# A change to a kernel

A Trainium2 kernel in Tile for eight cores. Each change is traced through the code before it is run; then its result is given, and at the end why.

## The inputs

From the reference program:

~~~python
D_MODEL = 2048
BATCH = 1
SEQ = 256
DEPTH = 1
HEAD_DIM = 128
ATTN_WIDTH = D_MODEL // 2
N_ATTN_HEADS = ATTN_WIDTH // HEAD_DIM
CONV_WIDTH = D_MODEL - ATTN_WIDTH
CONV_K = 3
IN_WIDTH = 3 * ATTN_WIDTH + 3 * CONV_WIDTH
D_FF = ((8 * D_MODEL // 3 + 255) // 256) * 256
N_MOD = 9
Q_BLOCK = 128
FFN_RES = 0.5
EPS = 1e-6
kernel_name = "hymba_stickbreak_shortconv_macaron_adaln"
_drawn_inputs = setup_float32
def setup_float32(seed: int = 0) -> dict:
    key = jax.random.key(0)
    ks = jax.random.split(key, 13)
    f32 = jnp.float32
    def nrm(k, shape, scale):
        return jax.random.normal(k, shape, f32) * scale
    return {
        "x": nrm(ks[0], (BATCH, SEQ, D_MODEL), 1.0),
        "c": nrm(ks[1], (BATCH, D_MODEL), 1.0),
        "w_ada": nrm(ks[2], (DEPTH, D_MODEL, N_MOD * D_MODEL), 0.5 * D_MODEL ** -0.5),
        "b_ada": nrm(ks[3], (DEPTH, N_MOD * D_MODEL), 0.02),
        "w1_gu": nrm(ks[4], (DEPTH, D_MODEL, 2 * D_FF), D_MODEL ** -0.5),
        "w1_down": nrm(ks[5], (DEPTH, D_FF, D_MODEL), D_FF ** -0.5),
        "w_in": nrm(ks[6], (DEPTH, D_MODEL, IN_WIDTH), D_MODEL ** -0.5),
        "q_norm_w": 1.0 + nrm(ks[7], (DEPTH, HEAD_DIM), 0.02),
        "k_norm_w": 1.0 + nrm(ks[8], (DEPTH, HEAD_DIM), 0.02),
        "conv_w": nrm(ks[9], (DEPTH, CONV_K, CONV_WIDTH), CONV_K ** -0.5),
        "w_out": nrm(ks[10], (DEPTH, D_MODEL, D_MODEL), D_MODEL ** -0.5),
        "w2_gu": nrm(ks[11], (DEPTH, D_MODEL, 2 * D_FF), D_MODEL ** -0.5),
        "w2_down": nrm(ks[12], (DEPTH, D_FF, D_MODEL), D_FF ** -0.5),
    }
def setup_float32(seed=0):
    import zlib
    import numpy as np
    out = dict(_drawn_inputs(seed))
    spreads = {}
    factors = {'q_norm_w': 28.813, 'k_norm_w': 25.244}
    for name, (base, spread) in spreads.items():
        noise = np.random.default_rng([zlib.crc32(name.encode()), seed]).standard_normal(out[name].shape)
        drawn = base * np.exp(spread * noise) if base else spread * noise
        out[name] = __import__('jax').numpy.asarray(drawn.astype(out[name].dtype))
    for name, factor in factors.items():
        out[name] = (out[name] * factor).astype(out[name].dtype)
    return out
def setup_inputs():
    return {k: jnp.asarray(v).astype(jnp.bfloat16) for k, v in setup_float32(0).items()}
~~~

## The kernel

This version passes the check below.

~~~python
from concourse import mybir, bass
BF = mybir.dt.bfloat16
F32 = mybir.dt.float32
ACT = mybir.ActivationFunctionType
ALU = mybir.AluOpType
ET = mybir.EngineType
EPS = 1e-6
D = 2048
FF = 704
QUEUE = 800000
def input_shard_spec():
    ax = ("core_a", "core_b", "hbm")
    return {"w1_down": (None, ax, None), "w2_down": (None, ax, None), "w_in": (None, None, "core_a")}
def kernel(tc, ins, outs):
    nc = tc.nc
    out = outs[0]
    pid = None
    issued = []
    def dma(out, in_):
        i = nc.sync.dma_start(out=out, in_=in_)
        size = max(out.nbytes(), 1 << 15)
        ahead = 0
        for j, n in reversed(issued):
            ahead += n
            if ahead > QUEUE:
                tc.add_manual_dep(i.ins, j.ins.name, mybir.DependencyInfo(mybir.DependencyClass.Sync, mybir.DependencyReason.DATA), reason="load queue")
                break
        issued.append((i, size))
        return i
    v, s, g, pe = nc.vector, nc.scalar, nc.gpsimd, nc.tensor
    with tc.sbuf_pool(name="sb", bufs=1) as sb, tc.psum_pool(name="pp", bufs=8) as pp:
        def ps(cols=512, dt=F32):
            return pp.tile([128, cols], dt, name="ps", tag="ps")
        def T(shape, dt, name, **kw):
            return sb.tile(shape, dt, name=name, **kw)
        r_ss = [T([128, 8, 2], F32, "r_ss0")]
        bufU = [T([128, 2048], BF, f"bufU{h}") for h in range(2)]
        bufP = [T([128, 2048], BF, f"bufP{h}") for h in range(2)]
        bufH = [T([128, 2080 - 16 * h], BF, f"bufH{h}") for h in range(2)]
        view = lambda b, f: b[:, 0:8 * f].rearrange("p (r f) -> p r f", r=8)
        r_h1 = [view(bufU[i], 256) for i in range(2)]
        r_fin = r_h1
        r_a1 = [view(bufP[h], 256) for h in range(2)]
        r_a2 = r_a1
        r_mx = r_a1
        r_h2 = [view(bufH[h], 260 - 2 * h) for h in range(2)]
        r_h3 = r_h2
        r_ss = [r[:] for r in r_ss]
        recvs = r_ss + [b[:] for b in bufU + bufP + bufH]
        w_gu = T([128, 16, 2, FF], BF, "w_gu")
        w_mx = T([128, 16, 128], BF, "w_mx")
        w_dn = T([128, 6, D], BF, "w_dn")
        w_in = T([128, 16, 768], BF, "w_in")
        w_out = T([128, 16, 256], BF, "w_out")
        ada = {}
        ORDER = [1, 0, 2, 4, 3, 5, 7, 6, 8]
        brow = T([128, 256], BF, "brow")
        xin = T([128, 2, 256], BF, "xin")
        cin = T([128, 16], BF, "cin")
        cw = T([128, 2, 3], BF, "cw")
        sel = T([128, 8], F32, "sel")
        isat = T([128, 1], F32, "isat")
        qkw = T([128, 2], BF, "qkw")
        def load_ada(k):
            m = ORDER[k]
            ada[k] = T([128, 16, 256], BF, f"ada{k}", tag=f"ada{k % 3}")
            for a in range(4):
                dma(out=ada[k][:, 4 * a:4 * a + 4, :], in_=ins["w_ada"][0].rearrange("(p k) n -> p k n", k=16)[:, 4 * a:4 * a + 4, bass.ds(pid * 256 + D * m, 256)])
        def load_gu(w):
            wv = w_gu[:].rearrange("p (r i) h f -> p i r h f", i=2)
            gv = w.rearrange("(r i p) n -> p i r n", p=128, i=2)
            for i in range(2):
                for q in range(4):
                    for hf in range(2):
                        if small:
                            small.pop(0)()
                        dma(out=wv[:, i, 2 * q:2 * q + 2, hf, :], in_=gv[:, i, 2 * q:2 * q + 2, bass.ds(pid * FF + 5632 * hf, FF)])
        def mix_gu():
            for q in range(2):
                for hf in range(2):
                    v.tensor_copy(w_mx[:, 8 * q:8 * q + 8, 64 * hf:64 * hf + 64], w_gu[:, 8 * q:8 * q + 8, hf, 640:704])
        def load_dn(w, c0=0):
            for c in range(c0, 5):
                for e in range(2):
                    dma(out=w_dn[:, c, 1024 * e:1024 * e + 1024], in_=w[128 * c:128 * c + 128, 1024 * e:1024 * e + 1024])
            dma(out=w_dn[64:128, 5, :], in_=w[640:704, :])
        def load_cw(a):
            dma(out=cw[:, a, :], in_=ins["conv_w"][0].rearrange("k n -> n k")[bass.ds((pid & 3) * 256 + 128 * a, 128), :])
        small = [
            lambda: None,
            lambda: None,
            lambda: None,
            lambda: None,
            lambda: load_cw(0),
            lambda: load_cw(1),
            lambda: dma(out=qkw[:, 0:1], in_=ins["q_norm_w"].rearrange("o n -> n o")),
            lambda: dma(out=qkw[:, 1:2], in_=ins["k_norm_w"].rearrange("o n -> n o")),
            lambda: dma(out=isat[:], in_=sel[:, bass.ds(pid, 1)]),
        ]
        v.memset(brow[:], 0.0)
        v.memset(sel[:, 0:4], 1.0)
        v.memset(sel[:, 4:8], 0.0)
        v.memset(w_dn[0:64, 5, :], 0.0)
        for e in range(2):
            dma(out=w_dn[:, 0, 1024 * e:1024 * e + 1024], in_=ins["w1_down"][0, 0:128, 1024 * e:1024 * e + 1024])
        dma(out=cin[:], in_=ins["c"][0].rearrange("(p k) -> p k", k=16))
        pid = nc.sync.partition_id()
        dma(out=xin[:], in_=ins["x"][0].rearrange("(h p) n -> p h n", p=128)[:, :, bass.ds(pid * 256, 256)])
        load_ada(0)
        dma(out=brow[0:9, :], in_=ins["b_ada"][0].rearrange("(m n) -> m n", m=9)[:, bass.ds(pid * 256, 256)])
        load_ada(1)
        load_gu(ins["w1_gu"][0])
        load_dn(ins["w1_down"][0], 1)
        load_ada(2)
        def load_in():
            inv = ins["w_in"][0].rearrange("(k p) n -> p k n", p=128)
            for ty in range(3):
                for a in range(4):
                    dma(out=w_in[:, 4 * a:4 * a + 4, 256 * ty:256 * ty + 256], in_=inv[:, 4 * a:4 * a + 4, bass.ds((pid & 3) * 256 + 1024 * ty, 256)])
        def load_out():
            for a in range(4):
                dma(out=w_out[:, 4 * a:4 * a + 4, :], in_=ins["w_out"][0].rearrange("(k p) n -> p k n", p=128)[:, 4 * a:4 * a + 4, bass.ds(pid * 256, 256)])
        ident = T([128, 128], BF, "ident")
        identF = T([128, 128], F32, "identF")
        oneD = T([128, 128], BF, "oneD")
        onesF = T([128, 128], F32, "onesF")
        ones1 = T([128, 1], BF, "ones1")
        nhalf = T([128, 4], F32, "nhalf")
        maskM = T([128, 128], BF, "maskM")
        zer = T([128, 257], F32, "zer")
        s.preload_act_table(ACT.Silu)
        g.memset(identF[:], 0.0)
        g.affine_select(out=identF[:], in_=identF[:], compare_op=ALU.not_equal, fill=1.0, base=0, pattern=[[-1, 128]], channel_multiplier=1)
        g.memset(maskM[:], 0.0)
        g.affine_select(out=maskM[:], in_=maskM[:], compare_op=ALU.is_gt, fill=-1e30, base=0, pattern=[[-1, 128]], channel_multiplier=1)
        v.tensor_copy(ident[:], identF[:])
        v.memset(onesF[:], 1.0)
        v.memset(ones1[:], 1.0)
        v.memset(oneD[:], 1.0 / 128)
        v.memset(nhalf[:], -0.5)
        v.memset(zer[:], 0.0)
        v.memset(zer[:, 0:1], 1.0)
        with tc.collective(replica_groups=[list(range(8))], shared_outs=recvs, sems=24) as cc:
            semi = [0]
            def bcast(dst, src, a2a=False):
                sem = cc.sems[semi[0]]
                semi[0] += 1
                kw = dict(rearrange="R p S f -> S p R f") if a2a else dict(repeat="R p f -> S p R f")
                n = cc.remote_dma_broadcast_einops(dst, src[:], remote_sem=sem, **kw)
                return lambda: cc.wait_inc(sem, n, acquire=[dst])
            with tc.manual_schedule(engines={ET.PE, ET.SP, ET.Activation, ET.DVE, ET.Pool}):
                body(nc, tc, ins, out, locals())
def body(nc, tc, ins, out, L):
    v, s, g, pe = nc.vector, nc.scalar, nc.gpsimd, nc.tensor
    T, ps, bcast = L["T"], L["ps"], L["bcast"]
    ident, identF, oneD, onesF, ones1, nhalf, maskM, zer = (L[k] for k in ("ident", "identF", "oneD", "onesF", "ones1", "nhalf", "maskM", "zer"))
    w_gu, w_mx, w_dn, w_in, w_out, ada, ORDER, brow = (L[k] for k in ("w_gu", "w_mx", "w_dn", "w_in", "w_out", "ada", "ORDER", "brow"))
    xin, cin, cw, qkw, isat = (L[k] for k in ("xin", "cin", "cw", "qkw", "isat"))
    r_ss, r_h1, r_a1, r_h2, r_mx, r_h3, r_a2, r_fin = (L[k] for k in ("r_ss", "r_h1", "r_a1", "r_h2", "r_mx", "r_h3", "r_a2", "r_fin"))
    mm = pe.matmul
    load_ada, load_in, load_out, load_gu, load_dn = (L[k] for k in ("load_ada", "load_in", "load_out", "load_gu", "load_dn"))
    mix_gu = L["mix_gu"]
    cact = T([128, 16], BF, "cact")
    s.activation(cact[:], cin[:], ACT.Silu)
    def warm(n):
        p = ps()
        for _ in range(n):
            mm(p[:], lhsT=oneD[:], rhs=oneD[:].unsqueeze(1).to_broadcast([128, 4, 128]), start=True, stop=True)
    mod = {}
    def mods(k):
        m = ORDER[k]
        p = ps(2)
        for i in range(2):
            for kk in range(16):
                mm(p[:, i:i + 1], lhsT=ada[k][:, kk, 128 * i:128 * i + 128], rhs=cact[:, kk:kk + 1], start=(kk == 0), stop=False)
            mm(p[:, i:i + 1], lhsT=brow[:, 128 * i:128 * i + 128], rhs=ident[:, m:m + 1], start=False, stop=True)
        t = T([128, 2], F32, f"mod{m}")
        if m in (1, 4, 7):
            v.tensor_scalar(t[:], p[:], 1.0, None, ALU.add)
        elif m in (2, 8):
            v.tensor_scalar(t[:], p[:], 0.5, None, ALU.mult)
        else:
            v.tensor_copy(t[:], p[:])
        mod[m] = t
    X0 = T([128, 2, 256], F32, "X0", tag="Xa")
    X1 = T([128, 2, 256], F32, "X1")
    pt = ps(512, BF)
    for i in range(2):
        for h in range(2):
            pe.transpose(pt[:, 256 * i + 128 * h:256 * i + 128 * h + 128], xin[:, h, 128 * i:128 * i + 128], ident[:])
    v.tensor_copy(X0[:].rearrange("p i t -> p (i t)"), pt[:])
    def ssq_sq(k, X, halves):
        t0, t1 = 128 * halves[0], 128 * halves[-1] + 128
        sq = T([128, 2, t1 - t0], BF, f"sq{k}", tag="sq", bufs=1)
        s.activation(sq[:], X[:, :, t0:t1], ACT.Square, scale=D ** -0.5)
        return sq
    def ssq_mm(sq, dst, split=False):
        n = sq.shape[-1] // 128
        p = ps(2)
        for a in range(n):
            for i in range(2):
                mm(p[:, a:a + 1], lhsT=sq[:, i, 128 * a:128 * a + 128], rhs=ones1[:], start=(i == 0), stop=(i == 1))
        if split:
            v.tensor_scalar(dst[:, 0:1], p[:, 0:1], EPS / 8, None, ALU.add)
            v.scalar_tensor_tensor(dst[:, 1:2], p[:, 0:1], EPS / 8, dst[:, 0:1], ALU.add, ALU.subtract)
        else:
            v.tensor_scalar(dst, p[:, 0:n], EPS / 8, None, ALU.add)
    def norm_recv(k, src, split=False):
        n = 1 if split else src.shape[-1]
        ms = T([128, n], F32, f"ms{k}")
        if split:
            v.tensor_reduce(ms[:], src, mybir.AxisListType.XY, ALU.add)
        else:
            v.tensor_reduce(ms[:], src.rearrange("p r n -> p n r"), mybir.AxisListType.X, ALU.add)
        r = T([128, n], F32, f"r{k}")
        g.tensor_tensor(r[:], ms[:], nhalf[:, 0:n], ALU.pow)
        p = ps(256)
        for a in range(n):
            dg = T([128, 128], F32, f"dg{k}_{a}", tag=f"dg{a}")
            v.tensor_scalar(dg[:], identF[:], r[:, a:a + 1], None, ALU.mult)
            mm(p[:, 128 * a:128 * a + 128], lhsT=onesF[:], rhs=dg[:], start=True, stop=True)
        return p
    def norm_bc(k, h):
        p = norm_recv(k, r_h2[h][:, :, 258 - 2 * h:260 - 2 * h], True)
        rs = T([128, 128], F32, f"rs{k}", tag=f"rs{(k - 1) % 2}")
        s.activation(rs[:], p[:, 0:128], ACT.Copy)
        return rs
    def h_send(k, h, X, sc, sh, dst, fill=lambda: None):
        n = 129 - h
        hb = T([128, 2 * n + 2], BF, f"hb{k}", tag=f"hb{h}")
        hv = hb[:, 0:2 * n].rearrange("p (i t) -> p i t", i=2)
        x = X[:, :, 128 * h:128 * h + 128]
        sq = ssq_sq(k, X, [h])
        if h == 0:
            v.tensor_copy(hv[:, :, 128:129], sh[:].rearrange("p (i o) -> p i o", o=1))
        s.activation(hv[:, 0, 0:128], x[:, 0, :], ACT.Copy, scale=sc[:, 0:1])
        v.tensor_scalar(hv[:, 1, 0:128], x[:, 1, :], sc[:, 1:2], None, ALU.mult)
        fill()
        ssq_mm(sq, hb[:, 2 * n:2 * n + 2], True)
        return bcast(dst, hb)
    def hk(buf, h, kc):
        n = 129 - h
        return buf[h][:, kc // 2, n * (kc % 2):n * (kc % 2) + n]
    ss0 = T([128, 2], F32, "ss0")
    ssq_mm(ssq_sq(0, X0, [0, 1]), ss0[:])
    w = bcast(r_ss[0], ss0)
    mods(0)
    load_ada(3)
    w()
    R = norm_recv(0, r_ss[0])
    xr = T([128, 2, 256], F32, "xr", tag="P")
    for i in range(2):
        v.tensor_tensor(xr[:, i, :], X0[:, i, :], R[:], ALU.mult)
    mods(1)
    load_ada(4)
    load_in()
    hb1 = T([128, 2, 256], BF, "hb1")
    s.activation(hb1[:, 0, :], xr[:, 0, :], ACT.Identity, scale=mod[1][:, 0:1], bias=mod[0][:, 0:1])
    v.tensor_scalar(hb1[:, 1, :], xr[:, 1, :], mod[1][:, 1:2], mod[0][:, 1:2], ALU.mult, ALU.add)
    h1w = [bcast(r_h1[i], hb1[:, i, :]) for i in range(2)]
    pg = [ps() for _ in range(6)]
    warm(8)
    for i in range(2):
        h1w[i]()
        for r in range(8):
            kc = 2 * r + i
            rhs = r_h1[i][:, r, :]
            last = kc == 15
            for c in range(5):
                for hf in range(2):
                    mm(pg[c][:, 256 * hf:256 * hf + 256], lhsT=w_gu[:, kc, hf, 128 * c:128 * c + 128], rhs=rhs,
                       start=(kc == 0 and hf == 0), stop=last, skip_group_check=True)
    mix_gu()
    for kc in range(16):
        mm(pg[5][:, 0:256], lhsT=w_mx[:, kc, :], rhs=r_h1[kc % 2][:, kc // 2, :], start=(kc == 0), stop=(kc == 15))
    act = T([128, 6, 256], BF, "act")
    v.memset(act[0:64, 5, :], 0.0)
    def glu(gp, up, dst, lo=0, src_lo=None):
        n = dst.shape[-1]
        sg = T([128, 256], F32, "sg", tag="sg", bufs=2)
        s.activation(sg[lo:128, 0:n], gp, ACT.Silu)
        v.tensor_tensor(dst, sg[lo:128, 0:n], up, ALU.mult)
    for c in range(5):
        glu(pg[c][:, 0:256], pg[c][:, 256:512], act[:, c, :])
    glu(pg[5][0:64, 0:256], pg[5][64:128, 0:256], act[64:128, 5, :], lo=64)
    load_out()
    dsrc = [T([128, 8, 256], BF, f"dsrc{h}") for h in range(2)]
    pq = {}
    def down_q(h, q, blocks=(0, 1, 2, 3)):
        if 0 in blocks:
            pq[h, q] = ps()
        p = pq[h, q]
        for b in blocks:
            kc = 4 * q + b
            for c in range(6):
                mm(p[:, 128 * b:128 * b + 128], lhsT=w_dn[:, c, 128 * kc:128 * kc + 128], rhs=act[:, c, 128 * h:128 * h + 128], start=(c == 0), stop=(c == 5))
        if 3 not in blocks:
            return
        o = dsrc[h][:, 2 * q:2 * q + 2, :].rearrange("p s f -> p (s f)")
        if q % 2:
            s.activation(o, p[:], ACT.Copy)
        else:
            v.tensor_copy(o, p[:])
    def sum8(recv, wait):
        wait()
        p = ps(256)
        for r in range(8):
            mm(p[:], lhsT=ident[:], rhs=recv[:, r, :], start=(r == 0), stop=(r == 7))
        return p
    def resid(X, p, gain, Xp, h):
        for i in range(2):
            v.scalar_tensor_tensor(X[:, i, 128 * h:128 * h + 128], p[:, 128 * i:128 * i + 128], gain[:, i:i + 1], Xp[:, i, 128 * h:128 * h + 128], ALU.mult, ALU.add)
    s.preload_act_table(ACT.Sigmoid)
    h2w, ssw = [None, None], [None, None]
    def mid(h, w):
        p = sum8(r_a1[h], w)
        resid(X1, p, mod[2], X0, h)
    def pay(h, fill=lambda: None):
        h2w[h] = h_send(1 + h, h, X1, mod[4], mod[3], r_h2[h], fill)
    cvg = T([128, 1], F32, "cvg")
    g.tensor_scalar(cvg[:], isat[:], -1.0, 1.0, ALU.mult, ALU.add)
    cwf = T([128, 2, 3], F32, "cwf")
    g.tensor_scalar(cwf[:], cw[:], cvg[:], None, ALU.mult)
    qkf = T([128, 1], F32, "qkf")
    g.tensor_tensor(qkf[:], qkw[:, 0:1], qkw[:, 1:2], ALU.mult)
    g.tensor_scalar(qkf[:], qkf[:], 128 ** -0.5, -1.0, ALU.mult, ALU.add)
    g.tensor_scalar(qkf[:], qkf[:], isat[:], 1.0, ALU.mult, ALU.add)
    cu = T([128, 2, 258], BF, "cu")
    g.memset(cu[:, :, 0:2], 0.0)
    cdiag = T([128, 3, 2, 128], BF, "cdiag")
    for k in range(3):
        for a in range(2):
            v.tensor_scalar(cdiag[:, k, a, :], ident[:], cwf[:, a, k:k + 1], None, ALU.mult)
    kT = T([128, 2, 256], BF, "kT")
    vS = T([128, 2, 256], BF, "vS")
    p_ = T([128, 2, 258], F32, "p_")
    P = T([128, 2, 258], F32, "P")
    shw = T([128, 3, 2], F32, "shw")
    shq = T([128, 2], F32, "shq")
    st = [dict(), dict()]
    def proj(h, slot, blocks=(0, 1)):
        if slot == 0:
            h2w[h]()
        n = 129 - h
        if 0 in blocks:
            st[h][slot] = ps()
        p = st[h][slot]
        for a in blocks:
            for kc in range(16):
                mm(p[:, n * a:n * a + n], lhsT=w_in[:, kc, 256 * slot + 128 * a:256 * slot + 128 * a + 128], rhs=hk(r_h2, h, kc), start=(kc == 0), stop=(kc == 15))
    def ev(h, slot):
        d = st[h]
        n = 129 - h
        pv = d[slot][:, 0:2 * n].rearrange("p (a t) -> p a t", a=2)
        if h == 0:
            v.tensor_copy(shw[:, slot, :].rearrange("p (a o) -> p a o", o=1), pv[:, :, 128:129])
            if slot == 0:
                v.tensor_scalar(shq[:], shw[:, 0, :], qkf[:], None, ALU.mult)
        t = T([128, 2, 128], F32, f"t{h}{slot}", tag=f"t{slot}")
        v.tensor_tensor(t[:], pv[:, :, 0:128], d["R"][:].unsqueeze(1).to_broadcast([128, 2, 128]), ALU.mult)
        if slot == 0:
            qT = T([128, 2, 128], BF, f"qT{h}")
            sq = T([128, 2, 128], BF, f"sqq{h}", tag="sqq")
            for a in range(2):
                s.activation(sq[:, a, :], t[:, a, :], ACT.Square, bias=shw[:, 0, a:a + 1])
            for a in range(2):
                s.activation(qT[:, a, :], t[:, a, :], ACT.Identity, scale=qkf[:], bias=shq[:, a:a + 1])
            d.update(qT=qT, sqq=sq)
        elif slot == 1:
            kk = T([128, 2, 128], F32, f"kk{h}", tag="kk")
            sq = T([128, 2, 128], BF, f"sqk{h}", tag="sqk")
            for a in range(2):
                s.activation(sq[:, a, :], t[:, a, :], ACT.Square, bias=shw[:, 1, a:a + 1])
            for a in range(2):
                v.tensor_scalar(kk[:, a, :], t[:, a, :], shw[:, 1, a:a + 1], None, ALU.add)
            d.update(kk=kk, sqk=sq)
        else:
            vT = T([128, 2, 128], BF, f"vT{h}")
            for a in range(2):
                s.activation(vT[:, a, :], t[:, a, :], ACT.Identity, bias=shw[:, 2, a:a + 1])
            d.update(vT=vT)
            v.tensor_tensor(cu[:, :, 2 + 128 * h:130 + 128 * h], d["kk"][:], vT[:], ALU.mult)
    def qn1(h):
        d = st[h]
        p = ps(4)
        for e, sq in enumerate((d["sqq"], d["sqk"])):
            for a in range(2):
                mm(p[:, 2 * e + a:2 * e + a + 1], lhsT=sq[:, a, :], rhs=oneD[:, 0:1], start=True, stop=True)
        ms = T([128, 4], F32, f"msk{h}")
        v.tensor_scalar(ms[:], p[:, 0:4], EPS, None, ALU.add)
        rq = T([128, 6], F32, f"rq{h}")
        g.tensor_tensor(rq[:, 0:4], ms[:], nhalf[:, 0:4], ALU.pow)
        g.tensor_scalar(rq[:, 4:6], rq[:, 0:2], -1.0, None, ALU.mult)
        d.update(rq=rq)
    def qn2(h):
        d = st[h]
        p = ps(256)
        for a in range(2):
            dg = T([128, 128], F32, f"dgk{h}{a}", tag=f"dg{a}")
            v.tensor_scalar(dg[:], identF[:], d["rq"][:, 2 + a:3 + a], None, ALU.mult)
            mm(p[:, 128 * a:128 * a + 128], lhsT=onesF[:], rhs=dg[:], start=True, stop=True)
        v.tensor_tensor(kT[:, :, 128 * h:128 * h + 128], d["kk"][:], p[:].rearrange("p (a t) -> p a t", a=2), ALU.mult)
    def vtr(h):
        d = st[h]
        p = ps(256, BF)
        for a in range(2):
            pe.transpose(p[:, 128 * a:128 * a + 128], d["vT"][:, a, :], ident[:])
        s.activation(vS[:, :, 128 * h:128 * h + 128], p[:].rearrange("p (a t) -> p a t", a=2), ACT.Copy)
    def zz(h):
        d = st[h]
        N = 128 * (h + 1)
        z = ps()
        sg = T([128, 2, 256], F32, f"sz{h}", tag="sz")
        at = T([128, 2, 256], BF, f"at{h}", tag="at")
        g.memset(p_[:, :, N:N + 1], 0.0)
        for a in range(2):
            mm(z[:, 256 * a + N - 128:256 * a + N], lhsT=ident[:], rhs=maskM[:], start=(a == 0), stop=False, skip_group_check=True)
            mm(z[:, 256 * a:256 * a + N], lhsT=d["qT"][:, a, :], rhs=kT[:, a, 0:N], start=False, stop=True, skip_group_check=True)
        for a in range(2):
            zv = z[:, 256 * a:256 * a + N]
            s.activation(p_[:, a, 0:N], zv, ACT.Sigmoid, scale=d["rq"][:, 4 + a:5 + a])
            s.activation(sg[:, a, 0:N], zv, ACT.Sigmoid, scale=d["rq"][:, a:a + 1])
            v.tensor_tensor_scan(P[:, a, 1:N + 1][:, ::-1], p_[:, a, 1:N + 1][:, ::-1], zer[:, 0:N], 0.0, ALU.mult, ALU.add)
            v.tensor_tensor(at[:, a, 0:N], sg[:, a, 0:N], P[:, a, 1:N + 1], ALU.mult)
        d.update(at=at)
    def conv(h):
        d = st[h]
        p = ps(256)
        for a in range(2):
            for k in range(3):
                mm(p[:, 128 * a:128 * a + 128], lhsT=cdiag[:, k, a, :], rhs=cu[:, a, k + 128 * h:k + 128 + 128 * h], start=(k == 0), stop=(k == 2))
        y = T([128, 256], F32, f"y{h}", tag="y")
        v.tensor_tensor(y[:], p[:], d["qT"][:].rearrange("p a t -> p (a t)"), ALU.mult)
        d.update(y=y)
    def aT(h):
        d = st[h]
        pa = ps(512, BF)
        for a in range(2):
            for b in range(h + 1):
                pe.transpose(pa[:, 256 * a + 128 * b:256 * a + 128 * b + 128], d["at"][:, a, 128 * b:128 * b + 128], ident[:])
        t_ = T([128, 2, 256], BF, f"aT{h}", tag="aT")
        N = 128 * (h + 1)
        pv = pa[:].rearrange("p (a s) -> p a s", a=2)
        s.activation(t_[:, 0, 0:N], pv[:, 0, 0:N], ACT.Copy)
        v.tensor_copy(t_[:, 1, 0:N], pv[:, 1, 0:N])
        d.update(aT=t_)
    def av(h):
        d = st[h]
        po = ps(256)
        for a in range(2):
            for b in range(h + 1):
                mm(po[:, 128 * a:128 * a + 128], lhsT=vS[:, a, 128 * b:128 * b + 128], rhs=d["aT"][:, a, 128 * b:128 * b + 128], start=(b == 0), stop=(b == h))
        ob = T([128, 256], BF, f"ob{h}")
        v.scalar_tensor_tensor(ob[:], po[:], isat[:], d["y"][:], ALU.mult, ALU.add)
        d["w"] = bcast(r_mx[h], ob)
    h3w, ss3 = [None, None], [None, None]
    X2 = T([128, 2, 256], F32, "X2", tag="Xa")
    def outp(h):
        st[h]["w"]()
        p = ps(256)
        for i in range(2):
            for kc in range(16):
                mm(p[:, 128 * i:128 * i + 128], lhsT=w_out[:, kc, 128 * i:128 * i + 128], rhs=r_mx[h][:, kc // 2, 128 * (kc % 2):128 * (kc % 2) + 128], start=(kc == 0), stop=(kc == 15))
        resid(X2, p, mod[5], X1, h)
    def pay3(h, fill=lambda: None):
        h3w[h] = h_send(3 + h, h, X2, mod[7], mod[6], r_h3[h], fill)
    for q in range(4):
        down_q(0, q)
    wA = bcast(r_a1[0], dsrc[0], a2a=True)
    mods(2)
    load_ada(5)
    down_q(1, 0)
    down_q(1, 1)
    mods(3)
    load_ada(6)
    mid(0, wA)
    mods(4)
    load_ada(7)
    load_gu(ins["w2_gu"][0])
    pay(0, lambda: down_q(1, 2, (0, 1)))
    down_q(1, 2, (2, 3))
    down_q(1, 3)
    wB = bcast(r_a1[1], dsrc[1], a2a=True)
    warm(3)
    proj(0, 0)
    st[0]["R"] = norm_bc(1, 0)
    ev(0, 0)
    proj(0, 1)
    ev(0, 1)
    mid(1, wB)
    pay(1, lambda: (qn1(0), proj(0, 2, (0,))))
    proj(0, 2, (1,))
    qn2(0)
    ev(0, 2)
    zz(0)
    vtr(0)
    conv(0)
    warm(3)
    proj(1, 0)
    st[1]["R"] = norm_bc(2, 1)
    aT(0)
    ev(1, 0)
    proj(1, 1, (0,))
    av(0)
    proj(1, 1, (1,))
    ev(1, 1)
    mods(5)
    load_ada(8)
    load_dn(ins["w2_down"][0])
    proj(1, 2, (0,))
    qn1(1)
    proj(1, 2, (1,))
    outp(0)
    qn2(1)
    ev(1, 2)
    mods(6)
    mods(7)
    pay3(0, lambda: vtr(1))
    zz(1)
    s.preload_act_table(ACT.Silu)
    conv(1)
    warm(2)
    aT(1)
    av(1)
    act2 = act
    shg = T([128, 11], F32, "shg")
    late = T([128, 6144], F32, "late", tag="w_in")
    pgs = [None, None]
    rs3 = [None, None]
    def blk(h, j):
        n, per = 129 - h, 3 + h
        return pgs[h][j // per], n * (j % per)
    def up2(h, ki):
        kc = 2 * (ki % 8) + ki // 8
        n = 129 - h
        if ki == 0:
            h3w[h]()
            pgs[h] = [ps() for _ in range(4 - h)]
        for j in range(10):
            p, o = blk(h, j)
            mm(p[:, o:o + n], lhsT=w_gu[:, kc, j % 2, 128 * (j // 2):128 * (j // 2) + 128], rhs=hk(r_h3, h, kc),
               start=(ki == 0 and o == 0), stop=(ki == 15), skip_group_check=True)
    def up2_mix(h):
        n = 129 - h
        p, o = blk(h, 10)
        for kc in range(16):
            mm(p[:, o:o + n], lhsT=w_mx[:, kc, :], rhs=hk(r_h3, h, kc), start=(kc == 0 and o == 0), stop=(kc == 15), skip_group_check=True)
    def glu2(h):
        n, per = 129 - h, 3 + h
        rs = rs3[h]
        tt = late[:, 1536 * h:1536 * h + 1408].rearrange("p (j t) -> p j t", t=128)
        done = 0
        for q in range(4 - h):
            m = min(per, 11 - per * q)
            pv = pgs[h][q][:, 0:n * m].rearrange("p (j t) -> p j t", t=n)
            if h == 0:
                v.tensor_copy(shg[:, per * q:per * q + m].rearrange("p (j o) -> p j o", o=1), pv[:, :, 128:129])
            v.tensor_tensor(tt[:, per * q:per * q + m, :], pv[:, :, 0:128], rs[:].unsqueeze(1).to_broadcast([128, m, 128]), ALU.mult)
            while done < 6 and (2 * done + 1 if done < 5 else 10) < per * q + m:
                c = done
                done += 1
                jg, ju = (2 * c, 2 * c + 1) if c < 5 else (10, 10)
                lo = 0 if c < 5 else 64
                hi = 128 if c < 5 else 64
                sg = T([128, 256], F32, "sg", tag="sg", bufs=2)
                s.activation(sg[lo:128, 0:128], tt[0:hi, jg, :], ACT.Silu, bias=shg[0:hi, jg:jg + 1])
                v.scalar_tensor_tensor(act2[lo:128, c, 128 * h:128 * h + 128], tt[lo:128, ju, :], shg[lo:128, ju:ju + 1], sg[lo:128, 0:128], ALU.add, ALU.mult)
    LAG = 8
    for k in range(16 + LAG):
        if k < 16:
            up2(0, k)
        if k == 1:
            rs3[0] = norm_bc(3, 0)
        if k == 3:
            outp(1)
        if k == 4:
            pay3(1)
        if k >= LAG:
            up2(1, k - LAG)
        if k == 14:
            rs3[1] = norm_bc(4, 1)
        if k == 11:
            mods(8)
            pG = ps(256)
            for i in range(2):
                dg = T([128, 128], F32, f"dgg{i}", tag=f"dg{i}")
                v.tensor_scalar(dg[:], identF[:], mod[8][:, i:i + 1], None, ALU.mult)
                mm(pG[:, 128 * i:128 * i + 128], lhsT=onesF[:], rhs=dg[:], start=True, stop=True)
            G3 = late[:, 3072:3328]
            s.activation(G3, pG[:], ACT.Copy)
            X2t = late[:, 4096:4608].rearrange("p (h f) -> p h f", h=2)
            for h in range(2):
                px = ps(256)
                for i in range(2):
                    mm(px[:, 128 * i:128 * i + 128], lhsT=X2[:, i, 128 * h:128 * h + 128], rhs=identF[:], start=True, stop=True)
                s.activation(X2t[:, h, :], px[:], ACT.Copy)
        if k == 15:
            mix_gu()
            up2_mix(0)
            glu2(0)
    up2_mix(1)
    glu2(1)
    dw = []
    for h in range(2):
        pd = [ps() for _ in range(4)]
        for c in range(6):
            for n in range(4):
                mm(pd[n][:], lhsT=act2[:, c, 128 * h:128 * h + 128], rhs=w_dn[:, c, 512 * n:512 * n + 512], start=(c == 0), stop=(c == 5))
        for n in range(4):
            o = dsrc[h][:, 2 * n:2 * n + 2, :].rearrange("p s f -> p (s f)")
            if n % 2:
                s.activation(o, pd[n][:], ACT.Copy)
            else:
                v.tensor_copy(o, pd[n][:])
        dw.append(bcast(r_a2[h], dsrc[h], a2a=True))
    fw = []
    for h in range(2):
        p = sum8(r_a2[h], dw[h])
        t = late[:, 3328 + 256 * h:3584 + 256 * h]
        v.tensor_tensor(t, p[:], G3, ALU.mult)
        fo = T([128, 256], BF, f"fo{h}")
        v.tensor_tensor(fo[:], t, X2t[:, h, :], ALU.add)
        fw.append(bcast(r_fin[h], fo))
    for h in range(2):
        fw[h]()
        nc.sync.dma_start(out=out[0, 128 * h:128 * h + 128, :], in_=r_fin[h].rearrange("p r f -> p (r f)"))
~~~

## The check

Each version is built for the chip and then run in the instruction-level simulator with its race detector on. The run must end, and the outputs must be finite and agree with the reference within bounds. A version can fail by a data race, a semaphore race, a deadlock, NaN or inf, wrong values, a read of memory that it has not written, or a refusal by the build. The simulator fills memory that was never written with NaN and refuses most reads of bytes that still belong to an earlier tile. Tile gives a tile its slot at its first write; tiles of one tag take their slots in the order in which the code first writes them, while other ready work may be reordered; a deadlock over slots is found when the kernel is built. The race detector takes semaphore waits and drains, with what follows from them, as order. Queue order serves between TensorE's matmuls and transposes, except in the row-tile case below; on another engine it does not order a compute instruction's write after an earlier compute instruction's read, whatever the distance. It also counts as data races, when nothing orders them, two engines on one PSUM bank and 32-partition quadrant, reads included; two matmuls from different row tiles of one tiling mode into one bank and quadrant; and two Pool instructions in which different Q7 cores both read or both write the same 16 partitions, the cores being counted from each operand's start partition. A wait on an engine's compute instruction covers its earlier compute instructions. Most reads of SBUF or PSUM bytes last written under another tensor's name are refused, padding included.

## Change 1, to the kernel above

~~~diff
--- before.py
+++ after.py
@@ -283,7 +283,6 @@
     for c in range(5):
         glu(pg[c][:, 0:256], pg[c][:, 256:512], act[:, c, :])
     glu(pg[5][0:64, 0:256], pg[5][64:128, 0:256], act[64:128, 5, :], lo=64)
-    load_out()
     dsrc = [T([128, 8, 256], BF, f"dsrc{h}") for h in range(2)]
     pq = {}
     def down_q(h, q, blocks=(0, 1, 2, 3)):
@@ -406,23 +405,35 @@
         for a in range(2):
             pe.transpose(p[:, 128 * a:128 * a + 128], d["vT"][:, a, :], ident[:])
         s.activation(vS[:, :, 128 * h:128 * h + 128], p[:].rearrange("p (a t) -> p a t", a=2), ACT.Copy)
-    def zz(h):
+    def zz1(h):
         d = st[h]
         N = 128 * (h + 1)
         z = ps()
-        sg = T([128, 2, 256], F32, f"sz{h}", tag="sz")
-        at = T([128, 2, 256], BF, f"at{h}", tag="at")
+        d.update(z=z)
+        d.update(sg=T([128, 2, 256], F32, f"sz{h}", tag="sz"), at=T([128, 2, 256], BF, f"at{h}", tag="at"))
         g.memset(p_[:, :, N:N + 1], 0.0)
         for a in range(2):
             mm(z[:, 256 * a + N - 128:256 * a + N], lhsT=ident[:], rhs=maskM[:], start=(a == 0), stop=False, skip_group_check=True)
             mm(z[:, 256 * a:256 * a + N], lhsT=d["qT"][:, a, :], rhs=kT[:, a, 0:N], start=False, stop=True, skip_group_check=True)
-        for a in range(2):
-            zv = z[:, 256 * a:256 * a + N]
-            s.activation(p_[:, a, 0:N], zv, ACT.Sigmoid, scale=d["rq"][:, 4 + a:5 + a])
-            s.activation(sg[:, a, 0:N], zv, ACT.Sigmoid, scale=d["rq"][:, a:a + 1])
-            v.tensor_tensor_scan(P[:, a, 1:N + 1][:, ::-1], p_[:, a, 1:N + 1][:, ::-1], zer[:, 0:N], 0.0, ALU.mult, ALU.add)
-            v.tensor_tensor(at[:, a, 0:N], sg[:, a, 0:N], P[:, a, 1:N + 1], ALU.mult)
-        d.update(at=at)
+    def zz2(h, a):
+        d = st[h]
+        N = 128 * (h + 1)
+        zv = d["z"][:, 256 * a:256 * a + N]
+        s.activation(p_[:, a, 0:N], zv, ACT.Sigmoid, scale=d["rq"][:, 4 + a:5 + a])
+        s.activation(d["sg"][:, a, 0:N], zv, ACT.Sigmoid, scale=d["rq"][:, a:a + 1])
+    def zz3(h, a):
+        N = 128 * (h + 1)
+        v.tensor_tensor_scan(P[:, a, 1:N + 1][:, ::-1], p_[:, a, 1:N + 1][:, ::-1], zer[:, 0:N], 0.0, ALU.mult, ALU.add)
+    def zz4(h, a):
+        d = st[h]
+        N = 128 * (h + 1)
+        v.tensor_tensor(d["at"][:, a, 0:N], d["sg"][:, a, 0:N], P[:, a, 1:N + 1], ALU.mult)
+    def zz(h):
+        zz1(h)
+        for a in range(2):
+            zz2(h, a)
+            zz3(h, a)
+            zz4(h, a)
     def conv(h):
         d = st[h]
         p = ps(256)
@@ -455,13 +466,15 @@
         d["w"] = bcast(r_mx[h], ob)
     h3w, ss3 = [None, None], [None, None]
     X2 = T([128, 2, 256], F32, "X2", tag="Xa")
-    def outp(h):
-        st[h]["w"]()
-        p = ps(256)
-        for i in range(2):
-            for kc in range(16):
-                mm(p[:, 128 * i:128 * i + 128], lhsT=w_out[:, kc, 128 * i:128 * i + 128], rhs=r_mx[h][:, kc // 2, 128 * (kc % 2):128 * (kc % 2) + 128], start=(kc == 0), stop=(kc == 15))
-        resid(X2, p, mod[5], X1, h)
+    po = {}
+    def outp(h, i):
+        if i == 0:
+            st[h]["w"]()
+            po[h] = ps(256)
+        for kc in range(16):
+            mm(po[h][:, 128 * i:128 * i + 128], lhsT=w_out[:, kc, 128 * i:128 * i + 128], rhs=r_mx[h][:, kc // 2, 128 * (kc % 2):128 * (kc % 2) + 128], start=(kc == 0), stop=(kc == 15))
+    def x2(h, i):
+        v.scalar_tensor_tensor(X2[:, i, 128 * h:128 * h + 128], po[h][:, 128 * i:128 * i + 128], mod[5][:, i:i + 1], X1[:, i, 128 * h:128 * h + 128], ALU.mult, ALU.add)
     def pay3(h, fill=lambda: None):
         h3w[h] = h_send(3 + h, h, X2, mod[7], mod[6], r_h3[h], fill)
     for q in range(4):
@@ -476,6 +489,7 @@
     mid(0, wA)
     mods(4)
     load_ada(7)
+    load_out()
     load_gu(ins["w2_gu"][0])
     pay(0, lambda: down_q(1, 2, (0, 1)))
     down_q(1, 2, (2, 3))
@@ -495,7 +509,10 @@
     zz(0)
     vtr(0)
     conv(0)
-    warm(3)
+    mods(5)
+    load_ada(8)
+    load_dn(ins["w2_down"][0])
+    warm(2)
     proj(1, 0)
     st[1]["R"] = norm_bc(2, 1)
     aT(0)
@@ -504,24 +521,30 @@
     av(0)
     proj(1, 1, (1,))
     ev(1, 1)
-    mods(5)
-    load_ada(8)
-    load_dn(ins["w2_down"][0])
+    mods(6)
     proj(1, 2, (0,))
     qn1(1)
     proj(1, 2, (1,))
-    outp(0)
+    mods(7)
     qn2(1)
     ev(1, 2)
-    mods(6)
-    mods(7)
+    outp(0, 0)
+    x2(0, 0)
+    zz1(1)
+    zz2(1, 0)
+    zz3(1, 0)
+    zz4(1, 0)
+    outp(0, 1)
+    x2(0, 1)
     pay3(0, lambda: vtr(1))
-    zz(1)
-    s.preload_act_table(ACT.Silu)
+    zz2(1, 1)
+    zz3(1, 1)
+    zz4(1, 1)
     conv(1)
-    warm(2)
+    warm(4)
     aT(1)
     av(1)
+    s.preload_act_table(ACT.Silu)
     act2 = act
     shg = T([128, 11], F32, "shg")
     late = T([128, 6144], F32, "late", tag="w_in")
@@ -571,16 +594,38 @@
             up2(0, k)
         if k == 1:
             rs3[0] = norm_bc(3, 0)
-        if k == 3:
-            outp(1)
         if k == 4:
+            outp(1, 0)
+            x2(1, 0)
+            outp(1, 1)
+            x2(1, 1)
+        if k == 5:
             pay3(1)
         if k >= LAG:
             up2(1, k - LAG)
-        if k == 14:
+        if k == 13:
             rs3[1] = norm_bc(4, 1)
         if k == 11:
-            mods(8)
+            X2t = late[:, 4096:4608].rearrange("p (h f) -> p h f", h=2)
+            px = ps()
+            for h in range(2):
+                for i in range(2):
+                    o = 256 * h + 128 * i
+                    mm(px[:, o:o + 128], lhsT=X2[:, i, 128 * h:128 * h + 128], rhs=identF[:], start=True, stop=True)
+            s.activation(X2t.rearrange("p h f -> p (h f)"), px[:], ACT.Copy)
+        if k == 15:
+            mix_gu()
+            up2_mix(0)
+            glu2(0)
+    up2_mix(1)
+    mods(8)
+    glu2(1)
+    dw = []
+    pd = [ps() for _ in range(4)]
+    for c in range(6):
+        for n in range(4):
+            mm(pd[n][:], lhsT=act2[:, c, 0:128], rhs=w_dn[:, c, 512 * n:512 * n + 512], start=(c == 0), stop=(c == 5))
+        if c == 2:
             pG = ps(256)
             for i in range(2):
                 dg = T([128, 128], F32, f"dgg{i}", tag=f"dg{i}")
@@ -588,31 +633,27 @@
                 mm(pG[:, 128 * i:128 * i + 128], lhsT=onesF[:], rhs=dg[:], start=True, stop=True)
             G3 = late[:, 3072:3328]
             s.activation(G3, pG[:], ACT.Copy)
-            X2t = late[:, 4096:4608].rearrange("p (h f) -> p h f", h=2)
-            for h in range(2):
-                px = ps(256)
-                for i in range(2):
-                    mm(px[:, 128 * i:128 * i + 128], lhsT=X2[:, i, 128 * h:128 * h + 128], rhs=identF[:], start=True, stop=True)
-                s.activation(X2t[:, h, :], px[:], ACT.Copy)
-        if k == 15:
-            mix_gu()
-            up2_mix(0)
-            glu2(0)
-    up2_mix(1)
-    glu2(1)
-    dw = []
-    for h in range(2):
-        pd = [ps() for _ in range(4)]
+    for n in range(4):
+        o = dsrc[0][:, 2 * n:2 * n + 2, :].rearrange("p s f -> p (s f)")
+        if n % 2:
+            s.activation(o, pd[n][:], ACT.Copy)
+        else:
+            v.tensor_copy(o, pd[n][:])
+    dw.append(bcast(r_a2[0], dsrc[0], a2a=True))
+    for n in range(4):
+        p = ps()
         for c in range(6):
-            for n in range(4):
-                mm(pd[n][:], lhsT=act2[:, c, 128 * h:128 * h + 128], rhs=w_dn[:, c, 512 * n:512 * n + 512], start=(c == 0), stop=(c == 5))
-        for n in range(4):
-            o = dsrc[h][:, 2 * n:2 * n + 2, :].rearrange("p s f -> p (s f)")
+            mm(p[:], lhsT=act2[:, c, 128:256], rhs=w_dn[:, c, 512 * n:512 * n + 512], start=(c == 0), stop=(c == 5))
+        if n < 3:
+            o = dsrc[1][:, 2 * n:2 * n + 2, :].rearrange("p s f -> p (s f)")
             if n % 2:
-                s.activation(o, pd[n][:], ACT.Copy)
+                s.activation(o, p[:], ACT.Copy)
             else:
-                v.tensor_copy(o, pd[n][:])
-        dw.append(bcast(r_a2[h], dsrc[h], a2a=True))
+                v.tensor_copy(o, p[:])
+        else:
+            s.activation(dsrc[1][:, 6, :], p[:, 0:256], ACT.Copy)
+            v.tensor_copy(dsrc[1][:, 7, :], p[:, 256:512])
+    dw.append(bcast(r_a2[1], dsrc[1], a2a=True))
     fw = []
     for h in range(2):
         p = sum8(r_a2[h], dw[h])
~~~

### Trace

1. The hunks in order.
 - `load_out()` leaves its place after the first `glu`.
 - `zz` becomes `zz1` (z bank, memset of `p_`, matmuls), `zz2` (two sigmoids), `zz3` (scan into `P`), `zz4` (product into `at`). Tags `sz`, `at`, `ps`.
 - `outp(h)` becomes `outp(h, i)` plus `x2(h, i)`, with the bank kept in `po[h]`.
 - `load_out()` returns between `load_ada(7)` and the second `load_gu`.
 - `mods(5)`, `load_ada(8)` and `load_dn` move before `proj(1, 0)`; `mods(6)` and `mods(7)` move up; `zz(1)` is interleaved with `outp(0, i)`; the Silu preload goes after `av(1)`.
 - In the k loop `outp(1, i)` is at k=4, `pay3(1)` at k=5, `norm_bc(4, 1)` at k=13; k=11 keeps only the X2 transposes, through one 512-column bank.
 - `mods(8)` follows `up2_mix(1)`; `pG`, `G3` move inside the first down loop at c == 2.
 - The second down half takes one bank per n; for n=3 the evacuation is split between ScalarE and VectorE.

2. Loads. Does `w_out` arrive before its reader, and can the SP queue lock? The order is ada5, ada6, ada7, out, gu, ada8, dn. ada7 shares tag `ada1` with ada4, last read by `mods(4)`, printed just before. ada8 shares `ada2` with ada5, read by `mods(5)`, printed just before; ada5 was loaded after `mods(2)`. `load_dn` overwrites `w_dn`, last read by `down_q(1, 3)`, far earlier. The dependency in `dma` always names an earlier load. `w_out` is first read in `outp(0, 0)`, well after its load. No edge points forward.

3. The mods. `ORDER[5..8]` is 5, 7, 6, 8. `x2` needs `mod[5]`: `mods(5)` is earlier. `pay3` needs `mod[7]` and `mod[6]`: `mods(6)` and `mods(7)` precede `pay3(0)`. `mod[8]` is read by `dgg` at c == 2, after `mods(8)`. Every name exists at its use.

4. `zz1(1)` to `zz4(1, 1)`. `rq` comes from `qn1(1)`, `kT` from `qn2(1)`, `qT` from `ev(1, 0)`, all printed earlier. N=256: memset of `p_[:, :, 256:257]`, sigmoids into 0:256, scan over 1:257 reversed, so every element read is written. Do `sz1` and `at1` take slots too early? `sz1` is first written in `zz2(1, 0)`, after the last read of `sz0` in `zz(0)`; `at1` in `zz4(1, 0)`, after `aT(0)` transposed `at0`. Within h=1 both a halves belong to the same tile. The slots follow code order.

5. Does `z` staying open across `outp(0, 1)` and `pay3(0)` exhaust the eight banks? Open then: `z`, `po[0]`, `vtr`'s bank, `ssq_mm`'s bank, with the slot 2 projection already drained by `ev(1, 2)`. `zz2(1, 1)` on ScalarE waits only for z matmuls issued before. Four banks, no circular wait.

6. `po[0]`: x2(0, 0) on VectorE reads columns 0:128 while `outp(0, 1)` writes 128:256 of the same bank. Is this a bank conflict? It is one tile, and Tile orders any two engines on the same bank within a tensor. The later `start=True` clears has_written bits but not data, as the Trainium skill's PSUM page states, and the first group is already complete. The local `po` in `av` hides the dictionary only inside `av`. Data and order both hold.

7. The remote buffers. `pay3(0)` overwrites peers' `r_h2[0]`. A peer's last reads are `proj(0, 2)` and `norm_bc(1, 0)`. `pay3(0)` reads X2, which needs `outp(0)`, which waits for every peer's `av(0)`; that depends on `vS` and `y`, built from those reads. `pay3(1)` needs `outp(1)` and every peer's `av(1)`, built from `proj(1, *)` and `norm_bc(2, 1)`. The final send into `r_a2[0]` (also `r_mx[0]`) depends on `up2(0)`, which waits for every peer's `pay3(0)` and so its `outp(0)` reads; `r_a2[1]` likewise through `pay3(1)`. Sends still number the same, each with its own semaphore, and each wait is printed after its matching send. No overwrite runs ahead of a peer's read.

8. The k loop. k=0 waits h3w[0] and takes four banks. k=1 takes one for the norm. k=4 takes `po[1]`, freed by `x2(1, 1)`; k=5 sends. k=8 waits h3w[1], set at k=5, and takes three more: seven open. k=11 takes px as the eighth; k=13 the norm after px is copied; `norm_bc(4, 1)` reads data awaited at k=8. At k=15 `glu2(0)` drains four. The banks suffice without a wait on later work.

9. k=11: px offsets 0, 128, 256, 384, each a complete start-and-stop group; the copy fills `late[4096:4608]`. Does `late` take `w_in`'s slot too soon? Its first write is here, after `proj(1, 2)` read `w_in`. Regions 0:1408, 1536:2944, 3072:3328, 3328:3840 and 4096:4608 are disjoint. X2's four quarters are written by k=4.

10. The tail. `pgs[1]` 3 + `mods(8)` 1 + `pd` 4 = 8; is `pG` a ninth that locks PE? `mods(8)`'s bank is freed by a VectorE operation issued before `glu2(1)`, and `pgs[1]` is drained by `glu2(1)`, whose matmuls precede on PE. `dgg` waits only on `mod[8]` and earlier dg0/dg1 readers. PE at c == 2 therefore waits for work that needs nothing later. `pG` sits in its own bank, so `pd`'s open groups keep their bits.

11. n=3: ScalarE reads p[:, 0:256] and VectorE p[:, 256:512], one bank and all quadrants. Reads against reads collide on silicon per the Trainium skill's PSUM page, so an order is needed. It is one tile, and Tile serializes same-bank accesses of two engines within a tensor, which supplies a semaphore. The slices written are 0-5 for n=0..2, then 6 and 7: `dsrc[1]` is complete.

12. The Silu preload now follows `av(1)`; the sigmoids of `zz2(1, 1)` precede it, and the next Silu is in `glu2(0)`. The build places loads for each function, so values do not depend on the hint. No new SBUF tile is added; the new PSUM reads by ScalarE or VectorE have one PSUM input each.

13. Nothing traced leads to a fault. The riskiest new access is the split n=3 evacuation of one bank by two engines, closed by p being a single tile whose same-bank accesses are ordered; the split `po` bank closes likewise. The forecast is a pass, with the residual risk in slot order among the reordered bank users.

Verdict before the run: it passes the check (chance of passing: 85 in 100).

### Result

The version passed the check.

## Why change 1 passed

A near version deadlocked:

~~~text
concourse.bass_interp.DeadlockException: Deadlock detected!
Tile ada8_899 (needed by I-900, InstDMACopy from kernel.py::20) is waiting for a slot of tag 'ada2' of pool 'sb' (bufs=1); all of that tag's slots are held by ada5_726.
If the tiles on a line above must be live at the same time, raise bufs= for their tag or give some of them another tag.
Core 0, ins I-901, InstDMACopy from kernel.py::20 deadlocked waiting for instruction I-900, InstDMACopy from kernel.py::20 to start in instruction I-901
Core 0, ins I-902, InstDMACopy from kernel.py::20 deadlocked waiting for instruction I-901, InstDMACopy from kernel.py::20 to start in instruction I-902
[cut]
~~~

From that version to this one:

~~~diff
--- before.py
+++ after.py
@@ -492,6 +492,4 @@
     load_out()
     load_gu(ins["w2_gu"][0])
-    load_ada(8)
-    load_dn(ins["w2_down"][0])
     pay(0, lambda: down_q(1, 2, (0, 1)))
     down_q(1, 2, (2, 3))
@@ -513,4 +511,6 @@
     conv(0)
     mods(5)
+    load_ada(8)
+    load_dn(ins["w2_down"][0])
     warm(2)
     proj(1, 0)
~~~

The easiest break was the point where the SP queue reloads `ada2` and `w_dn`. `load_ada(8)` writes the slot of `ada5` (8 % 3 and 5 % 3 are both 2), which is freed only once `mods(5)` has read it. `load_dn` overwrites `w_dn`, last read by `down_q(1, 3)`. This version prints `mods(5)` immediately before `load_ada(8)` and `load_dn`, long after `down_q(1, 3)`, so both waits point backwards.

The near version printed the two loads before `pay(0, lambda: down_q(1, 2, (0, 1)))`. Its message shows `ada8_899` waiting for the slot held by `ada5_726`, with the SP copies I-901 and I-902 stuck behind I-900.

The rest of the ring is cut from the message, so what follows is likely, read from the code. The printed `down_q(1, 2)` then reads a `w_dn` that `load_dn` writes first in code order. TensorE waits for `load_dn`, `load_dn` stands behind `ada8` on SP, and `ada8` waits for `mods(5)`, which stands after `down_q` on TensorE.

That `ada5` holds the slot comes from the message and from the tag `ada{k % 3}`; that a slot is held until its tile's last reader is Tile's rule, which the message does not state. Moving only `load_ada(8)` down would leave `down_q(1, 2)` reading `w2_down` (not run).

On a chip. No chip run of this version is shown, and a pass in the simulator leaves that open.

The trace in hindsight. The forecast was right. Step 2 decided it: it named both backward waits, `ada5` read by `mods(5)` and `w_dn` last read by `down_q(1, 3)`.

Two steps have false words. Step 5: `zz2(1, 1)` "waits only for z matmuls issued before". It also needs `rq` from `qn1(1)` on Pool, and it rewrites `p_[:, 1, :]`, which `zz3(0, 1)` read on VectorE. All of these are printed earlier, so no cycle follows. Step 10: `dgg` "waits only on `mod[8]` and earlier dg0/dg1 readers". It also reads `identF` and stands on VectorE behind the work of `glu2(1)`, which waits for ScalarE's Silu; that work is printed earlier too, so the step's conclusion holds.

The counts hold: 3 + 1 + 4 = 8 banks in step 10, the `late` regions in step 9, slices 0-5 then 6 and 7 in step 11. The pass settles, for the simulator, the doubt in step 13 about slot order and the split reads of one bank. No step rested on left-out lines.

To carry over. When a load on an in-order queue is moved, check that the last reader of the slot it takes is printed before it, and that the last reader of every buffer loaded behind it on that queue is printed before that buffer's own load. A reader of a buffer rewritten in place, printed after the load, both waits for it and gets the new data; a reader of the slot's earlier tile, printed after the load, keeps the load waiting.
